# Vector-engine steady state rolled into a hardware loop, with per-producer gate semaphores, a four-group TensorE loop body and paired K/V staging copies

A Trainium2 kernel in Tile, reviewed for correctness before it was run.

## The reference

~~~python
import numpy as np
def setup_inputs():
    batch, heads, seq, dim = (8, 12, 1024, 64)
    return {'Q': np.random.randn(batch, heads, seq, dim).astype(np.float32), 'K': np.random.randn(batch, heads, seq, dim).astype(np.float32), 'V': np.random.randn(batch, heads, seq, dim).astype(np.float32), 'stride': 64}
def reference(Q: np.ndarray, K: np.ndarray, V: np.ndarray, stride: int) -> np.ndarray:
    batch, heads, seq, dim = Q.shape
    scale = 1.0 / np.sqrt(dim)
    result = np.zeros_like(V)
    for i in range(seq):
        attend_positions = np.arange(0, seq, stride)
        q = Q[:, :, i:i + 1, :].copy()
        k = K[:, :, attend_positions, :].copy()
        v = V[:, :, attend_positions, :].copy()
        scores = np.einsum('bhqd,bhkd->bhqk', q, k) * scale
        weights = np.exp(scores - np.max(scores, axis=-1, keepdims=True))
        weights = weights / (np.sum(weights, axis=-1, keepdims=True) + 1e-10)
        result[:, :, i, :] = np.einsum('bhqk,bhkd->bhqd', weights, v)[:, :, 0, :]
    return result.astype(np.float32)
import numpy as _np_drawn
_drawn = setup_inputs
def setup_inputs():
    _np_drawn.random.seed(228257001)
    return _drawn()
~~~

## The kernel before

This version passed the check below.

~~~python
import dataclasses
import math
from contextlib import ExitStack
import concourse.bass as bass
import concourse.tile as tile
from concourse import bass_utils, mybir
from concourse._compat import with_exitstack
FP32 = mybir.dt.float32
BF16 = mybir.dt.bfloat16
I16 = mybir.dt.int16
I32 = mybir.dt.int32
AF = mybir.ActivationFunctionType
ALU = mybir.AluOpType
def _ap_with(ap: bass.AP, new_ap, extra_offset: int = 0) -> bass.AP:
    return dataclasses.replace(
        ap, ap=[list(p) for p in new_ap], offset=ap.offset + extra_offset
    )
def _copy(nc, out: bass.AP, in_: bass.AP):
    sides = [
        mybir.BassSymbolicTensorAccessPattern(
            ap=side.ap, dtype=side.dtype, bass_ap=side,
            is_dma=True, for_custom_bir_dma=True,
        )
        for side in (in_, out)
    ]
    return nc.sync.add_instruction(
        mybir.InstDMACopy(
            name=nc.get_next_instruction_name(), engine=mybir.EngineType.SP,
            ins=sides[:1], outs=sides[1:], queue="qSPDynamicHW",
            mode="Copy",
        )
    )
class Program:
    ENGINES = ("PE", "DVE", "ACT", "POOL", "SP")
    def __init__(self, nc, tc):
        self.nc, self.tc, self.ops = nc, tc, []
        self.writer, self.readers = {}, {}
    def op(self, engine, fn, reads=(), writes=(), after=(), lane=None, gate=None, gates=(), looped=False, last=False):
        i = len(self.ops)
        deps, own = set(after), set()
        for k in reads:
            deps.add(self.writer.get(k))
            own.add(self.writer.get(k))
        for k in writes:
            deps.update(self.readers.get(k, ()))
            deps.add(self.writer.get(k))
            own.add(self.writer.get(k))
        deps.discard(None)
        for k in reads:
            self.readers.setdefault(k, []).append(i)
        for k in writes:
            self.writer[k], self.readers[k] = i, []
        self.ops.append(dict(
            engine=engine, fn=fn, lane=lane or engine, deps=deps, own=own,
            gate=gate, gates=gates, last=last, looped=looped or engine == "PE",
        ))
        return i
    def plan(self):
        known = {e: {} for e in self.ENGINES}
        before = {e: {} for e in self.ENGINES}
        signals = set()
        carriers = {}
        for i, o in enumerate(self.ops):
            if o["gate"]:
                carriers.setdefault(o["gate"], []).append(i)
        def learn(e, d):
            for k, v in self.ops[d]["done"].items():
                known[e][k] = max(known[e].get(k, -1), v)
        for i, o in enumerate(self.ops):
            e, waits, gate_waits = o["engine"], [], list(o["gates"])
            for gate, n in o["gates"]:
                assert carriers[gate][n - 1] < i, (i, gate, n)
                learn(e, carriers[gate][n - 1])
            for d in sorted(o["deps"], reverse=True):
                p = self.ops[d]
                if p["lane"] == e and (e == "PE" or d not in o["own"]):
                    continue
                if known[e].get(p["lane"], -1) >= d:
                    continue
                assert not o["looped"], ("needs more gates", i, e, d, p["lane"])
                while d is not None and self.ops[d]["gate"]:
                    later = (j for j in range(d + 1, i) if self.ops[j]["lane"] == p["lane"])
                    d = next(later, None)
                if d is None:
                    d = self.ops.index(p)
                    gate_waits.append((p["gate"], carriers[p["gate"]].index(d) + 1))
                else:
                    waits.append(d)
                learn(e, d)
            o["waits"], o["gates"] = waits, gate_waits
            signals.update(waits)
            done = dict(known[e])
            if o["lane"] == e:
                for k, v in before[e].items():
                    done[k] = max(done.get(k, -1), v)
                before[e] = done
            done[o["lane"]] = i
            o["done"] = done
        counts = {}
        for i, o in enumerate(self.ops):
            transfer = o["lane"] != o["engine"]
            o["step"] = 16 if transfer else int(i in signals or o["engine"] == "PE" or o["last"])
            if o["gate"]:
                assert not transfer and i not in signals, (i, o)
                o["step"] = 0
            assert o["step"] or o["gate"] or not o["looped"], (i, o)
            if o["step"]:
                counts[o["lane"]] = counts.get(o["lane"], 0) + o["step"]
            o["count"] = counts.get(o["lane"], 0)
        return counts, list(carriers)
    def emit(self, loops):
        nc = self.nc
        engines = {
            "PE": nc.tensor, "DVE": nc.vector, "ACT": nc.scalar,
            "POOL": nc.gpsimd, "SP": nc.sync,
        }
        counts, names = self.plan()
        sems = {lane: nc.alloc_semaphore(f"at_{lane}") for lane in counts}
        gates = {name: nc.alloc_semaphore(f"gate_{name}") for name in names}
        with self.tc.tile_critical(no_gpsimd_drain=True):
            for e, at in (("ACT", 0), ("DVE", 64), ("POOL", 64)):
                engines[e].addr_align(128, offset=at, max_nops=0)
            for o in self.ops:
                if o["looped"]:
                    continue
                for gate, n in o["gates"]:
                    engines[o["engine"]].wait_ge(gates[gate], n)
                for d in o["waits"]:
                    p = self.ops[d]
                    engines[o["engine"]].wait_ge(sems[p["lane"]], p["count"])
                r = o["fn"]()
                if o["gate"]:
                    r.then_inc(gates[o["gate"]], 1)
                elif o["step"]:
                    r.then_inc(sems[o["lane"]], o["step"])
            nc.sync.wait_ge(sems["ACT"], counts["ACT"])
            for loop in loops:
                loop(sems, gates)
        stores = [(sems[lane], n) for lane, n in counts.items() if lane.startswith("out")]
        return stores, [*sems.values(), *gates.values()]
@with_exitstack
def kernel_body(
    ctx: ExitStack,
    tc: tile.TileContext,
    Q: bass.AP,
    K: bass.AP,
    V: bass.AP,
    stride: int,
    out: bass.AP,
):
    nc = tc.nc
    B, H, S, D = Q.shape
    NK = S // stride
    scale = 1.0 / math.sqrt(D)
    P = 128
    HG = 4
    NG = B * H // HG
    NH = B * H
    NC = NG // 2
    SD = S * D
    NB = 16
    TURN = 2
    AHEAD = 3
    EPS = 1e-10
    assert NH == NG * HG == 96 and S == 1024 and D == 64 and NK == 16
    sb = ctx.enter_context(tc.tile_pool(name="sb", bufs=1))
    ps = ctx.enter_context(tc.tile_pool(name="ps", bufs=1, space=bass.MemoryType.PSUM))
    edge = sb.tile([P, 32], FP32, name="edge")
    big = sb.tile([P, NB, 32 * D], FP32, name="big")
    qb = [sb.tile([P, 32 * D], BF16, name=f"qb{i}") for i in range(4)]
    qt = [sb.tile([P, 32 * D], BF16, name=f"qt{i}") for i in range(2)]
    s_t = [sb.tile([P, 32, NK], FP32, name=f"s_t{i}") for i in range(2)]
    diff = [sb.tile([P, 32, NK], FP32, name=f"diff{i}") for i in range(2)]
    ex = [sb.tile([P, 32, NK + 1], FP32, name=f"ex{i}") for i in range(2)]
    w_n = [sb.tile([P, 32, NK], BF16, name=f"w_n{i}") for i in range(2)]
    w_t = [sb.tile([P, 8, 64], BF16, name=f"w_t{i}") for i in range(2)]
    top = [sb.tile([P, 32], FP32, name=f"top{i}") for i in range(2)]
    total = [sb.tile([P, 32], FP32, name=f"total{i}") for i in range(2)]
    rec = [sb.tile([P, 32], FP32, name=f"rec{i}") for i in range(2)]
    k_all = sb.tile([P, NG, 2, 2, 32], BF16, name="k_all")
    v_all = sb.tile([P, NG, 4, D], BF16, name="v_all")
    k_cur = [sb.tile([P, 2, 2, 32], BF16, name=f"k_cur{i}") for i in range(2)]
    v_cur = [sb.tile([P, 4, D], BF16, name=f"v_cur{i}") for i in range(2)]
    s_sel = sb.tile([P, 4], FP32, name="s_sel")
    identity = sb.tile([P, P], BF16, name="identity")
    perm_v = sb.tile([P, 2, 2, 2, 2, NK], BF16, name="perm_v")
    spare, later = big[:, NB - 1], big[:, NB - 2]
    k_raw = spare[:, 0 : NC * D].rearrange("p (n d) -> p n d", d=D)
    v_raw = spare[:, NC * D : 2 * NC * D].rearrange("p (n d) -> p n d", d=D)
    later_bf = later.bitcast(BF16)
    k_bf, k_r, v_bf, v_rep, v_rep2 = [
        later_bf[:, i * NC * D : (i + 1) * NC * D].rearrange("p (n d) -> p n d", d=D) for i in range(5)
    ]
    sc_ps = [ps.tile([P, 512], FP32, name=f"sc{i}") for i in range(2)]
    o_ps = [ps.tile([P, 2, 512], FP32, name=f"o{i}") for i in range(2)]
    prog = Program(nc, tc)
    op = prog.op
    def load(g):
        n, b = 32, g % NB
        over = {NB - 1: ["k_raw", "v_raw"], NB - 2: ["k_bf0", "k_bf1", "k_r", "v_bf", "v_rep0", "v_rep1"]}
        op("SP", lambda: _copy(
            nc, big[:, b], _ap_with(Q, [[HG * SD // n, n], [1, HG * SD // n]], g * HG * SD),
        ), writes=[f"b{b}a", f"b{b}b"] + (over.get(g) or []), lane=f"q{b}")
    def store(g, n):
        b = g % NB
        op("SP", lambda: send(g, n), lane="out8" if n < 2 and b % 2 else f"out{b // 2}",
           reads=[f"b{i % NB}{h}" for i in range(g, g + n) for h in "ab"])
    def send(g, n):
        o = big[:, g % NB : g % NB + n]
        return _copy(
            nc,
            _ap_with(out, [[16 * D, P], [2 * SD, 2 * n], [1, 16 * D]], g * HG * SD),
            _ap_with(o, [o.ap[0], [1, 1], [1, 32 * n * D]]),
        )
    def first_loads():
        def rows(name, tile_, src, i0, n, lane):
            op("SP", lambda: nc.sync.dma_start(tile_[:, i0 : i0 + n], _ap_with(
                src, [[stride * D, P], [2 * HG * SD, n], [1, D]], 2 * HG * SD * i0,
            )), writes=[name], lane=lane)
        op("SP", lambda: nc.sync.dma_start(big[:, 0], _ap_with(Q, [[32 * D, P], [1, 32 * D]])),
           writes=["b0a", "b0b"], lane="q0")
        rows("k_raw", k_raw, K, 0, NC, "out6")
        load(1)
        rows("v_raw", v_raw, V, 0, NC, "out7")
        for g in range(2, NB - 2):
            load(g)
    def constants():
        op("POOL", lambda: nc.gpsimd.memset(identity, 0.0), writes=["identity"])
        op("POOL", lambda: nc.gpsimd.affine_select(
            out=identity, in_=identity, compare_op=ALU.not_equal, fill=1.0, base=0,
            pattern=[[-1, P]], channel_multiplier=1,
        ), reads=["identity"], writes=["identity"])
        for c in range(2):
            for b in range(2):
                op("POOL", lambda c=c, b=b: nc.gpsimd.tensor_copy(
                    out=perm_v[:, c, b],
                    in_=_ap_with(
                        identity, [identity.ap[0], [0, 2], [32, 2], [1, NK]], 64 * c + 16 * b
                    ),
                ), reads=["identity"], writes=[f"perm{c}{b}"])
        op("DVE", lambda: nc.vector.memset(k_all, 0.0), writes=["k_zero"])
        for i in range(2):
            op("DVE", lambda i=i: nc.vector.memset(ex[i], EPS), writes=[f"ex{i}"])
        op("DVE", lambda: nc.vector.tensor_reduce(
            out=s_sel,
            in_=identity.rearrange("p (b e u k) -> p u e b k", b=2, e=2, u=2),
            op=ALU.max, axis=mybir.AxisListType.XY,
        ), reads=["identity"], writes=["s_sel"])
    def key_rows():
        op("ACT", lambda: nc.scalar.copy(k_bf[:, 0:6], k_raw[:, 0:6]), reads=["k_raw"], writes=["k_bf0"])
        op("POOL", lambda: nc.gpsimd.tensor_copy(out=k_bf[:, 6:], in_=k_raw[:, 6:]),
           reads=["k_raw"], writes=["k_bf1"])
        op("DVE", lambda: nc.vector.transpose(
            k_r.rearrange("p n d -> p (n d)").bitcast(I32), k_bf.rearrange("p n d -> p (n d)").bitcast(I32),
        ), reads=["k_bf0", "k_bf1"], writes=["k_r"])
    def keys(c, s, e):
        fn = nc.vector.tensor_copy if e == "DVE" else nc.scalar.copy
        src, b, u = 32 * (2 * c + s // 2), s % 2, s // 2
        op(e, lambda: fn(
            k_all[32 * s : 32 * s + 32, c::2, :, b, NK * u : NK * u + NK],
            k_r[src : src + 32].rearrange("p n (a k f) -> p a n f k", a=2, f=2)[:, b],
        ), reads=["k_r", "k_zero"], writes=[f"k{c}{s}"])
    def value_sums(n):
        for c in range(2):
            r = nc.tensor.matmul(
                o_ps[n][:, c, 0 : NC * D // 2],
                lhsT=perm_v[:, n].rearrange("p b e u k -> p (b e u k)"),
                rhs=v_bf[:, 6 * c : 6 * c + 6], start=True, stop=True,
            )
        return r
    def value_rows():
        op("POOL", lambda: nc.gpsimd.tensor_copy(out=v_bf, in_=v_raw), reads=["v_raw"],
           writes=["v_bf"], gate="stV")
        for n in range(2):
            op("PE", None, reads=["v_bf"] + [f"perm{n}{b}" for b in range(2)],
               writes=[f"o{n}"], gates=[("stV", 1)])
    def value_copy(n):
        to = (v_rep, v_rep2)[n]
        op("ACT", lambda: nc.scalar.copy(
            to.rearrange("p (c n) d -> p c (n d)", c=2), o_ps[n][:, :, 0 : NC * D // 2],
        ), reads=[f"o{n}"], writes=[f"v_rep{n}"], gate="ev")
    def value_blocks(n, xs):
        rep = (v_rep, v_rep2)[n]
        for x in xs:
            if n == 0:
                op("DVE", lambda x=x: nc.vector.tensor_scalar(
                    out=v_all[:, n::2, x], in0=rep, scalar1=s_sel[:, x : x + 1], scalar2=None,
                    op0=ALU.mult,
                ), reads=[f"v_rep{n}", "s_sel"], writes=[f"v_all{n}{x}"])
            else:
                op("ACT", lambda x=x: nc.scalar.activation(
                    out=v_all[:, n::2, x], in_=rep, func=AF.Copy, bias=0.0, scale=s_sel[:, x : x + 1],
                ), reads=[f"v_rep{n}", "s_sel"], writes=[f"v_all{n}{x}"])
    half = 16 * D
    def cast_a(g):
        q, b = big[:, g % NB], qb[g % 4]
        op("ACT", lambda: nc.scalar.copy(b[:, half:], q[:, half:]),
           reads=[f"b{g % NB}{h}" for h in "ab"], writes=[f"qb{g % 4}1"])
    def cast_p(g):
        q, b = big[:, g % NB], qb[g % 4]
        op("POOL", lambda: nc.gpsimd.tensor_copy(out=b[:, 0:half], in_=q[:, 0:half]),
           reads=[f"b{g % NB}{h}" for h in "ab"], writes=[f"qb{g % 4}0"])
    def turn_over(g):
        op("DVE", lambda: nc.vector.transpose(qt[g % 2].bitcast(I32), qb[g % 4].bitcast(I32)),
           reads=[f"qb{g % 4}0", f"qb{g % 4}1"], writes=[f"qt{g % 2}"], gate="turned")
    def place_k(g):
        op("POOL", lambda: nc.gpsimd.tensor_copy(
            out=k_cur[g % 2].rearrange("p f b x -> p (f b x)").bitcast(I32),
            in_=k_all[:, g].rearrange("p f b x -> p (f b x)").bitcast(I32),
        ), reads=["k_zero"] + [f"k{g % 2}{s}" for s in range(4)], writes=[f"k_cur{g % 2}"])
    def place_v(g):
        op("POOL", lambda: nc.gpsimd.tensor_copy(
            out=v_cur[g % 2].rearrange("p x d -> p (x d)").bitcast(I32),
            in_=v_all[:, g].rearrange("p x d -> p (x d)").bitcast(I32),
        ), reads=[f"v_all{g % 2}{x}" for x in range(4)], writes=[f"v_cur{g % 2}"])
    def scores(g):
        op("PE", None, reads=[f"qt{g % 2}", f"k_cur{g % 2}"], writes=[f"sc{g % 2}"],
           gates=[("turned", g + 1)])
    def spread(g):
        op("DVE", lambda: nc.vector.transpose(
            s_t[g % 2].rearrange("p n k -> p (n k)"), sc_ps[g % 2],
        ), reads=[f"sc{g % 2}"], writes=[f"s_t{g % 2}"])
    def maximum(g):
        op("DVE", lambda: nc.vector.tensor_reduce(
            out=top[g % 2], in_=s_t[g % 2], op=ALU.max, axis=mybir.AxisListType.X,
        ), reads=[f"s_t{g % 2}"], writes=[f"top{g % 2}"])
    def subtract(g):
        op("POOL", lambda: nc.gpsimd.tensor_tensor(
            out=diff[g % 2], in0=s_t[g % 2],
            in1=top[g % 2].unsqueeze(2).to_broadcast([P, 32, NK]), op=ALU.subtract,
        ), reads=[f"s_t{g % 2}", f"top{g % 2}"], writes=[f"diff{g % 2}"])
    def raise_(g):
        op("ACT", lambda: nc.scalar.activation(
            out=ex[g % 2][:, :, 0:NK], in_=diff[g % 2], func=AF.Exp, bias=0.0, scale=scale,
        ), reads=[f"diff{g % 2}"], writes=[f"ex{g % 2}"])
    def add_up(g):
        op("DVE", lambda: nc.vector.tensor_reduce(
            out=total[g % 2], in_=ex[g % 2], op=ALU.add, axis=mybir.AxisListType.X,
        ), reads=[f"ex{g % 2}"], writes=[f"total{g % 2}"])
    def invert(g):
        op("DVE", lambda: nc.vector.reciprocal(rec[g % 2], total[g % 2]),
           reads=[f"total{g % 2}"], writes=[f"rec{g % 2}"])
    def normalise(g):
        op("POOL", lambda: nc.gpsimd.tensor_tensor(
            out=w_n[g % 2], in0=ex[g % 2][:, :, 0:NK],
            in1=rec[g % 2].unsqueeze(2).to_broadcast([P, 32, NK]), op=ALU.mult,
        ), reads=[f"ex{g % 2}", f"rec{g % 2}"], writes=[f"w_n{g % 2}"])
    def weights_back(g):
        op("DVE", lambda: nc.vector.transpose(
            _ap_with(w_t[g % 2], [w_t[g % 2].ap[0], [64, 8], [1, 2], [2, 32]]),
            w_n[g % 2].rearrange("p n k -> p (n k)"),
        ), reads=[f"w_n{g % 2}"], writes=[f"w_t{g % 2}"], gate="wt")
    def outputs(g, h):
        op("PE", None, reads=[f"w_t{g % 2}", f"v_cur{g % 2}"], writes=[f"o{h}"],
           gates=[("ev", 2 * g + h + 1)] + ([("wt", g + 1)] if h == 0 else []))
    def evict(g, h):
        o = o_ps[h].rearrange("p c (t x d) -> p x (c t) d", t=2, d=D)
        to = big[:, g % NB].rearrange("p (x t d) -> p x t d", x=4, t=8)[:, :, 4 * h : 4 * h + 4]
        op("ACT", lambda: nc.scalar.copy(to, o), reads=[f"o{h}"], writes=[f"b{g % NB}{'ab'[h]}"],
           gate=None if g == NG - 1 else "ev")
    first_loads()
    constants()
    key_rows()
    for s in range(4):
        keys(0, s, "DVE" if s < 2 else "ACT")
    place_k(0)
    cast_a(0)
    cast_p(0)
    for s in range(4):
        keys(1, s, "DVE")
    turn_over(0)
    value_rows()
    place_k(1)
    scores(0)
    value_copy(0)
    cast_a(1)
    cast_p(1)
    value_copy(1)
    cast_a(2)
    value_blocks(0, range(2))
    order = [("S", 0, 1), ("S", 1, 1), ("S", 2, 2), ("L", 16, 1), ("L", 17, 1), ("S", 4, 2), ("L", 18, 1), ("L", 19, 1),
             ("S", 6, 2), ("L", 20, 1), ("L", 21, 1), ("S", 8, 2), ("L", 22, 1), ("L", 23, 1)]
    order += [("S", g, 2) for g in range(10, 22, 2)]
    def issue(done, flush=False):
        while order:
            kind, g, some = order[0]
            need = g + some - 1 if kind == "S" else g - NB + 1
            if not flush and need > done:
                return
            order.pop(0)
            if kind == "L":
                load(g)
            else:
                store(g, some)
    def on(f, g, *a):
        if 0 <= g < NG:
            f(g, *a)
    for n in range(NG + 4):
        on(evict, n - 3, 1)
        if n < NG:
            spread(n)
        if n == 0:
            maximum(n)
        on(turn_over, n + 1)
        if n == 0:
            value_blocks(0, range(2, 4))
        elif n < NG:
            maximum(n)
        on(add_up, n - 1)
        on(weights_back, n - 2)
        on(invert, n - 1)
        if n == NG - 1:
            for g in range(AHEAD):
                op("DVE", lambda: nc.vector.nop(), gate="turned")
        on(place_k, n + 2)
        on(cast_p, n + 2)
        if n < NG:
            subtract(n)
        on(place_v, n - 1)
        on(normalise, n - 1)
        if n + 1 < NG + AHEAD:
            scores(n + 1)
        for h in range(2):
            on(outputs, n - 2, h)
        on(cast_a, n + 3)
        if n < NG:
            raise_(n)
        if n < 2:
            value_blocks(1, range(2 * n, 2 * n + 2))
        if n == 1:
            load(NB - 2)
            load(NB - 1)
        on(evict, n - 2, 0)
        issue(n - 3 if n + 3 < NG else n - 4)
    issue(NG, flush=True)
    def pe_stream(sems, gates):
        pe = nc.tensor
        def score_products(g):
            for f in range(2):
                for e in range(2):
                    for b in range(2):
                        c = 2 * b + e
                        r = pe.matmul(
                            sc_ps[g % 2][32 * c : 32 * c + 32], lhsT=k_cur[g % 2][:, f, b],
                            rhs=_ap_with(
                                qt[g % 2], [qt[g % 2].ap[0], [D, 8], [16 * D, 2], [2, 32]],
                                extra_offset=8 * D * e + f,
                            ),
                            start=f == 0, stop=f == 1, tile_position=(0, 32 * c),
                        )
            r.then_inc(sems["PE"], 1)
        def output_products(g, h):
            for t in range(4):
                for b in range(2):
                    half_b = slice(64 * b, 64 * b + 64)
                    r = pe.matmul(
                        o_ps[h][half_b, t // 2, 256 * (t % 2) : 256 * (t % 2) + 256],
                        lhsT=w_t[g % 2][half_b, 4 * h + t],
                        rhs=v_cur[g % 2][half_b].rearrange("p x d -> p (x d)"),
                        start=True, stop=True, tile_position=(64 * b, 64 * b),
                    )
            r.then_inc(sems["PE"], 1)
        pe.wait_ge(gates["stV"], 1)
        for n in range(2):
            value_sums(n).then_inc(sems["PE"], 1)
        for g in range(AHEAD):
            pe.wait_ge(gates["turned"], g + 1)
            score_products(g)
        with pe.Fori(0, NG // TURN):
            for j in range(TURN):
                pe.wait_ge(gates["turned"], j + AHEAD + 1)
                score_products(j + AHEAD)
                for h in range(2):
                    pe.wait_ge(gates["ev"], 2 * j + h + 1)
                    if h == 0:
                        pe.wait_ge(gates["wt"], j + 1)
                    output_products(j, h)
            for name, n in (("turned", 1), ("wt", 1), ("ev", 2)):
                pe.sem_inc(gates[name], -n * TURN)
    pending, sems = prog.emit([pe_stream])
    with tc.tile_critical(sync_engine=mybir.EngineType.Pool, no_gpsimd_drain=True) as landed:
        for sem, n in pending:
            nc.gpsimd.wait_ge(sem, n)
        nc.clear_and_free_semaphores(sems)
    tc.no_sync_barrier()
    end = send(NG - 2, 2)
    tc.declare_no_dep(end.ins, landed, reason="waits for the older stores alone")
_INS = ['Q', 'K', 'V', 'stride']
_OUTS = [((8, 12, 1024, 64), 'float32')]
_NUMBERS = {'stride': 64}
def kernel(**inputs):
    import numpy as _np
    import concourse.bacc as _bacc
    import concourse.tile as _tile
    from concourse import mybir as _mybir
    from concourse.bass_utils import run_bass_kernel_spmd as _run
    nc = _bacc.Bacc("TRN2", target_bir_lowering=False, num_devices=1)
    arrays, args = {}, []
    for name in _INS:
        if name in _NUMBERS:
            args.append(_NUMBERS[name])
            continue
        a = _np.ascontiguousarray(inputs[name])
        if a.dtype.kind in "iu":
            a = a.astype(_np.int64)
        arrays[f"in_{name}_dram"] = a
        args.append(nc.dram_tensor(f"in_{name}_dram", a.shape, _mybir.dt.from_np(a.dtype), kind="ExternalInput").ap())
    for i, (shape, dtype) in enumerate(_OUTS):
        dt = _mybir.dt.from_np(_np.dtype(dtype))
        args.append(nc.dram_tensor(f"out_{i}_dram", shape, dt, kind="ExternalOutput").ap())
    with _tile.TileContext(nc) as tc:
        kernel_body(tc, *args)
    r = _run(nc, [arrays], core_ids=[0])
    got = tuple(r.results[0][f"out_{i}_dram"] for i in range(len(_OUTS)))
    return got[0]
~~~

## The change

The change replaces twenty unrolled Vector iterations (n = 2 to 21) with a five-trip `dve.Fori` whose body covers four groups, so the Vector instruction stream shrinks. Each input the loop waits for gets its own counting gate (`sc`, `qa`, `qp`, `ex`, `wn`, `own`), which the loop lowers at the end of a trip so that its wait values stay constant. The last Vector iterations are marked `late` and emitted after the loop with their waits reduced by 20. The TensorE loop grows to four groups per trip, and the K and V staging copies handle two groups at once in four-slot rings.

~~~diff
--- before.py
+++ after.py
@@ -34,9 +34,9 @@
     ENGINES = ("PE", "DVE", "ACT", "POOL", "SP")
     def __init__(self, nc, tc):
         self.nc, self.tc, self.ops = nc, tc, []
         self.writer, self.readers = {}, {}
-    def op(self, engine, fn, reads=(), writes=(), after=(), lane=None, gate=None, gates=(), looped=False, last=False):
+    def op(self, engine, fn, reads=(), writes=(), after=(), lane=None, gate=None, gates=(), looped=False, late=False, last=False):
         i = len(self.ops)
         deps, own = set(after), set()
         for k in reads:
             deps.add(self.writer.get(k))
@@ -51,9 +51,9 @@
         for k in writes:
             self.writer[k], self.readers[k] = i, []
         self.ops.append(dict(
             engine=engine, fn=fn, lane=lane or engine, deps=deps, own=own,
-            gate=gate, gates=gates, last=last, looped=looped or engine == "PE",
+            gate=gate, gates=gates, last=last, late=late, looped=looped or engine == "PE",
         ))
         return i
     def plan(self):
         known = {e: {} for e in self.ENGINES}
@@ -98,42 +98,48 @@
             o["done"] = done
         counts = {}
         for i, o in enumerate(self.ops):
             transfer = o["lane"] != o["engine"]
-            o["step"] = 16 if transfer else int(i in signals or o["engine"] == "PE" or o["last"])
+            o["step"] = 16 if transfer else int(i in signals or o["looped"] or o["last"])
             if o["gate"]:
                 assert not transfer and i not in signals, (i, o)
                 o["step"] = 0
             assert o["step"] or o["gate"] or not o["looped"], (i, o)
             if o["step"]:
                 counts[o["lane"]] = counts.get(o["lane"], 0) + o["step"]
             o["count"] = counts.get(o["lane"], 0)
         return counts, list(carriers)
+    def put(self, o, sems, gates, less):
+        engine = self.engines[o["engine"]]
+        for gate, n in o["gates"]:
+            engine.wait_ge(gates[gate], n - less.get(gate, 0))
+        for d in o["waits"]:
+            p = self.ops[d]
+            engine.wait_ge(sems[p["lane"]], p["count"])
+        r = o["fn"]()
+        if o["gate"]:
+            r.then_inc(gates[o["gate"]], 1)
+        elif o["step"]:
+            r.then_inc(sems[o["lane"]], o["step"])
+    def rest(self, sems, gates, less):
+        for o in self.ops:
+            if o["late"]:
+                self.put(o, sems, gates, less)
     def emit(self, loops):
         nc = self.nc
-        engines = {
+        engines = self.engines = {
             "PE": nc.tensor, "DVE": nc.vector, "ACT": nc.scalar,
             "POOL": nc.gpsimd, "SP": nc.sync,
         }
         counts, names = self.plan()
         sems = {lane: nc.alloc_semaphore(f"at_{lane}") for lane in counts}
         gates = {name: nc.alloc_semaphore(f"gate_{name}") for name in names}
         with self.tc.tile_critical(no_gpsimd_drain=True):
-            for e, at in (("ACT", 0), ("DVE", 64), ("POOL", 64)):
+            for e, at in (("ACT", 0), ("DVE", 0), ("POOL", 112)):
                 engines[e].addr_align(128, offset=at, max_nops=0)
             for o in self.ops:
-                if o["looped"]:
-                    continue
-                for gate, n in o["gates"]:
-                    engines[o["engine"]].wait_ge(gates[gate], n)
-                for d in o["waits"]:
-                    p = self.ops[d]
-                    engines[o["engine"]].wait_ge(sems[p["lane"]], p["count"])
-                r = o["fn"]()
-                if o["gate"]:
-                    r.then_inc(gates[o["gate"]], 1)
-                elif o["step"]:
-                    r.then_inc(sems[o["lane"]], o["step"])
+                if not o["looped"] and not o["late"]:
+                    self.put(o, sems, gates, {})
             nc.sync.wait_ge(sems["ACT"], counts["ACT"])
             for loop in loops:
                 loop(sems, gates)
         stores = [(sems[lane], n) for lane, n in counts.items() if lane.startswith("out")]
@@ -158,9 +164,10 @@
     NH = B * H
     NC = NG // 2
     SD = S * D
     NB = 16
-    TURN = 2
+    TURN = 4
+    FIRST, LAST, ROUNDS = 2, 22, 4
     AHEAD = 3
     EPS = 1e-10
     assert NH == NG * HG == 96 and S == 1024 and D == 64 and NK == 16
     sb = ctx.enter_context(tc.tile_pool(name="sb", bufs=1))
@@ -178,10 +185,12 @@
     total = [sb.tile([P, 32], FP32, name=f"total{i}") for i in range(2)]
     rec = [sb.tile([P, 32], FP32, name=f"rec{i}") for i in range(2)]
     k_all = sb.tile([P, NG, 2, 2, 32], BF16, name="k_all")
     v_all = sb.tile([P, NG, 4, D], BF16, name="v_all")
-    k_cur = [sb.tile([P, 2, 2, 32], BF16, name=f"k_cur{i}") for i in range(2)]
-    v_cur = [sb.tile([P, 4, D], BF16, name=f"v_cur{i}") for i in range(2)]
+    k_two = [sb.tile([P, 2, 2, 2, 32], BF16, name=f"k_two{i}") for i in range(2)]
+    v_two = [sb.tile([P, 2, 4, D], BF16, name=f"v_two{i}") for i in range(2)]
+    k_cur = [k_two[i // 2][:, i % 2] for i in range(4)]
+    v_cur = [v_two[i // 2][:, i % 2] for i in range(4)]
     s_sel = sb.tile([P, 4], FP32, name="s_sel")
     identity = sb.tile([P, P], BF16, name="identity")
     perm_v = sb.tile([P, 2, 2, 2, 2, NK], BF16, name="perm_v")
     spare, later = big[:, NB - 1], big[:, NB - 2]
@@ -294,65 +303,86 @@
     half = 16 * D
     def cast_a(g):
         q, b = big[:, g % NB], qb[g % 4]
         op("ACT", lambda: nc.scalar.copy(b[:, half:], q[:, half:]),
-           reads=[f"b{g % NB}{h}" for h in "ab"], writes=[f"qb{g % 4}1"])
+           reads=[f"b{g % NB}{h}" for h in "ab"], writes=[f"qb{g % 4}1"], gate="qa")
     def cast_p(g):
         q, b = big[:, g % NB], qb[g % 4]
         op("POOL", lambda: nc.gpsimd.tensor_copy(out=b[:, 0:half], in_=q[:, 0:half]),
-           reads=[f"b{g % NB}{h}" for h in "ab"], writes=[f"qb{g % 4}0"])
-    def turn_over(g):
-        op("DVE", lambda: nc.vector.transpose(qt[g % 2].bitcast(I32), qb[g % 4].bitcast(I32)),
-           reads=[f"qb{g % 4}0", f"qb{g % 4}1"], writes=[f"qt{g % 2}"], gate="turned")
+           reads=[f"b{g % NB}{h}" for h in "ab"], writes=[f"qb{g % 4}0"], gate="qp")
+    def turn(g):
+        return nc.vector.transpose(qt[g % 2].bitcast(I32), qb[g % 4].bitcast(I32))
+    def turn_over(g, **how):
+        op("DVE", lambda: turn(g), reads=[f"qb{g % 4}0", f"qb{g % 4}1"], writes=[f"qt{g % 2}"],
+           gate="turned", gates=[("qa", g + 1), ("qp", g + 1)], **how)
+    def place(to, from_, g, n, needs, writes):
+        dims = " ".join("pgabx"[: len(to.shape)])
+        flat = f"{dims} -> p ({dims[2:]})"
+        op("POOL", lambda: nc.gpsimd.tensor_copy(
+            out=to[:, g % 4 % 2 : g % 4 % 2 + n].rearrange(flat).bitcast(I32),
+            in_=from_[:, g : g + n].rearrange(flat).bitcast(I32),
+        ), reads=needs, writes=writes)
+    def pair(g):
+        return 1 if g < 2 else 0 if g % 2 else 2
     def place_k(g):
-        op("POOL", lambda: nc.gpsimd.tensor_copy(
-            out=k_cur[g % 2].rearrange("p f b x -> p (f b x)").bitcast(I32),
-            in_=k_all[:, g].rearrange("p f b x -> p (f b x)").bitcast(I32),
-        ), reads=["k_zero"] + [f"k{g % 2}{s}" for s in range(4)], writes=[f"k_cur{g % 2}"])
+        n = pair(g)
+        if n:
+            place(k_two[g % 4 // 2], k_all, g, n,
+                  ["k_zero"] + [f"k{i % 2}{s}" for i in range(g, g + n) for s in range(4)],
+                  [f"k_cur{i % 4}" for i in range(g, g + n)])
     def place_v(g):
-        op("POOL", lambda: nc.gpsimd.tensor_copy(
-            out=v_cur[g % 2].rearrange("p x d -> p (x d)").bitcast(I32),
-            in_=v_all[:, g].rearrange("p x d -> p (x d)").bitcast(I32),
-        ), reads=[f"v_all{g % 2}{x}" for x in range(4)], writes=[f"v_cur{g % 2}"])
+        n = pair(g)
+        if n:
+            place(v_two[g % 4 // 2], v_all, g, n,
+                  [f"v_all{i % 2}{x}" for i in range(g, g + n) for x in range(4)],
+                  [f"v_cur{i % 4}" for i in range(g, g + n)])
     def scores(g):
-        op("PE", None, reads=[f"qt{g % 2}", f"k_cur{g % 2}"], writes=[f"sc{g % 2}"],
-           gates=[("turned", g + 1)])
-    def spread(g):
-        op("DVE", lambda: nc.vector.transpose(
-            s_t[g % 2].rearrange("p n k -> p (n k)"), sc_ps[g % 2],
-        ), reads=[f"sc{g % 2}"], writes=[f"s_t{g % 2}"])
-    def maximum(g):
-        op("DVE", lambda: nc.vector.tensor_reduce(
-            out=top[g % 2], in_=s_t[g % 2], op=ALU.max, axis=mybir.AxisListType.X,
-        ), reads=[f"s_t{g % 2}"], writes=[f"top{g % 2}"])
+        op("PE", None, reads=[f"qt{g % 2}", f"k_cur{g % 4}"], writes=[f"sc{g % 2}"],
+           gates=[("turned", g + 1)], gate="sc")
+    def lay(g):
+        return nc.vector.transpose(s_t[g % 2].rearrange("p n k -> p (n k)"), sc_ps[g % 2])
+    def spread(g, **how):
+        op("DVE", lambda: lay(g), reads=[f"sc{g % 2}"], writes=[f"s_t{g % 2}"],
+           gate="own" if how.get("looped") else None, gates=[("sc", g + 1)], **how)
+    def highest(g):
+        return nc.vector.tensor_reduce(out=top[g % 2], in_=s_t[g % 2], op=ALU.max, axis=mybir.AxisListType.X)
+    def maximum(g, **how):
+        op("DVE", lambda: highest(g), reads=[f"s_t{g % 2}"], writes=[f"top{g % 2}"],
+           gates=[("own", 2 * (g - FIRST) + 1)] if how.get("looped") else [], **how)
     def subtract(g):
         op("POOL", lambda: nc.gpsimd.tensor_tensor(
             out=diff[g % 2], in0=s_t[g % 2],
             in1=top[g % 2].unsqueeze(2).to_broadcast([P, 32, NK]), op=ALU.subtract,
         ), reads=[f"s_t{g % 2}", f"top{g % 2}"], writes=[f"diff{g % 2}"])
     def raise_(g):
         op("ACT", lambda: nc.scalar.activation(
             out=ex[g % 2][:, :, 0:NK], in_=diff[g % 2], func=AF.Exp, bias=0.0, scale=scale,
-        ), reads=[f"diff{g % 2}"], writes=[f"ex{g % 2}"])
-    def add_up(g):
-        op("DVE", lambda: nc.vector.tensor_reduce(
-            out=total[g % 2], in_=ex[g % 2], op=ALU.add, axis=mybir.AxisListType.X,
-        ), reads=[f"ex{g % 2}"], writes=[f"total{g % 2}"])
-    def invert(g):
-        op("DVE", lambda: nc.vector.reciprocal(rec[g % 2], total[g % 2]),
-           reads=[f"total{g % 2}"], writes=[f"rec{g % 2}"])
+        ), reads=[f"diff{g % 2}"], writes=[f"ex{g % 2}"], gate="ex")
+    def sums(g):
+        return nc.vector.tensor_reduce(out=total[g % 2], in_=ex[g % 2], op=ALU.add, axis=mybir.AxisListType.X)
+    def add_up(g, **how):
+        op("DVE", lambda: sums(g), reads=[f"ex{g % 2}"], writes=[f"total{g % 2}"],
+           gate="own" if how.get("looped") else None, gates=[("ex", g + 1)], **how)
+    def inverse(g):
+        return nc.vector.reciprocal(rec[g % 2], total[g % 2])
+    def invert(g, **how):
+        op("DVE", lambda: inverse(g), reads=[f"total{g % 2}"], writes=[f"rec{g % 2}"],
+           gates=[("own", 2 * (g + 1 - FIRST) + 2)] if how.get("looped") else [], **how)
     def normalise(g):
         op("POOL", lambda: nc.gpsimd.tensor_tensor(
             out=w_n[g % 2], in0=ex[g % 2][:, :, 0:NK],
             in1=rec[g % 2].unsqueeze(2).to_broadcast([P, 32, NK]), op=ALU.mult,
-        ), reads=[f"ex{g % 2}", f"rec{g % 2}"], writes=[f"w_n{g % 2}"])
-    def weights_back(g):
-        op("DVE", lambda: nc.vector.transpose(
+        ), reads=[f"ex{g % 2}", f"rec{g % 2}"], writes=[f"w_n{g % 2}"], gate="wn")
+    def back(g):
+        return nc.vector.transpose(
             _ap_with(w_t[g % 2], [w_t[g % 2].ap[0], [64, 8], [1, 2], [2, 32]]),
             w_n[g % 2].rearrange("p n k -> p (n k)"),
-        ), reads=[f"w_n{g % 2}"], writes=[f"w_t{g % 2}"], gate="wt")
+        )
+    def weights_back(g, **how):
+        op("DVE", lambda: back(g), reads=[f"w_n{g % 2}"], writes=[f"w_t{g % 2}"], gate="wt",
+           gates=[("wn", g + 1)], **how)
     def outputs(g, h):
-        op("PE", None, reads=[f"w_t{g % 2}", f"v_cur{g % 2}"], writes=[f"o{h}"],
+        op("PE", None, reads=[f"w_t{g % 2}", f"v_cur{g % 4}"], writes=[f"o{h}"],
            gates=[("ev", 2 * g + h + 1)] + ([("wt", g + 1)] if h == 0 else []))
     def evict(g, h):
         o = o_ps[h].rearrange("p c (t x d) -> p x (c t) d", t=2, d=D)
         to = big[:, g % NB].rearrange("p (x t d) -> p x t d", x=4, t=8)[:, :, 4 * h : 4 * h + 4]
@@ -391,28 +421,29 @@
             if kind == "L":
                 load(g)
             else:
                 store(g, some)
-    def on(f, g, *a):
+    def on(f, g, *a, **how):
         if 0 <= g < NG:
-            f(g, *a)
+            f(g, *a, **how)
     for n in range(NG + 4):
+        how = dict(looped=FIRST <= n < LAST, late=n >= LAST)
         on(evict, n - 3, 1)
         if n < NG:
-            spread(n)
+            spread(n, **how)
         if n == 0:
             maximum(n)
-        on(turn_over, n + 1)
+        on(turn_over, n + 1, **how)
         if n == 0:
             value_blocks(0, range(2, 4))
         elif n < NG:
-            maximum(n)
-        on(add_up, n - 1)
-        on(weights_back, n - 2)
-        on(invert, n - 1)
+            maximum(n, **how)
+        on(add_up, n - 1, **how)
+        on(weights_back, n - 2, **how)
+        on(invert, n - 1, **how)
         if n == NG - 1:
             for g in range(AHEAD):
-                op("DVE", lambda: nc.vector.nop(), gate="turned")
+                op("DVE", lambda: nc.vector.nop(), gate="turned", late=True)
         on(place_k, n + 2)
         on(cast_p, n + 2)
         if n < NG:
             subtract(n)
@@ -440,24 +471,24 @@
                 for e in range(2):
                     for b in range(2):
                         c = 2 * b + e
                         r = pe.matmul(
-                            sc_ps[g % 2][32 * c : 32 * c + 32], lhsT=k_cur[g % 2][:, f, b],
+                            sc_ps[g % 2][32 * c : 32 * c + 32], lhsT=k_cur[g % 4][:, f, b],
                             rhs=_ap_with(
                                 qt[g % 2], [qt[g % 2].ap[0], [D, 8], [16 * D, 2], [2, 32]],
                                 extra_offset=8 * D * e + f,
                             ),
                             start=f == 0, stop=f == 1, tile_position=(0, 32 * c),
                         )
-            r.then_inc(sems["PE"], 1)
+            r.then_inc(gates["sc"], 1)
         def output_products(g, h):
             for t in range(4):
                 for b in range(2):
                     half_b = slice(64 * b, 64 * b + 64)
                     r = pe.matmul(
                         o_ps[h][half_b, t // 2, 256 * (t % 2) : 256 * (t % 2) + 256],
                         lhsT=w_t[g % 2][half_b, 4 * h + t],
-                        rhs=v_cur[g % 2][half_b].rearrange("p x d -> p (x d)"),
+                        rhs=v_cur[g % 4][half_b].rearrange("p x d -> p (x d)"),
                         start=True, stop=True, tile_position=(64 * b, 64 * b),
                     )
             r.then_inc(sems["PE"], 1)
         pe.wait_ge(gates["stV"], 1)
@@ -476,9 +507,31 @@
                         pe.wait_ge(gates["wt"], j + 1)
                     output_products(j, h)
             for name, n in (("turned", 1), ("wt", 1), ("ev", 2)):
                 pe.sem_inc(gates[name], -n * TURN)
-    pending, sems = prog.emit([pe_stream])
+    def dve_stream(sems, gates):
+        dve = nc.vector
+        with dve.Fori(0, (LAST - FIRST) // ROUNDS):
+            for j in range(ROUNDS):
+                g = FIRST + j
+                dve.wait_ge(gates["sc"], g + 1)
+                lay(g).then_inc(gates["own"], 1)
+                dve.wait_ge(gates["qa"], g + 2)
+                dve.wait_ge(gates["qp"], g + 2)
+                turn(g + 1).then_inc(gates["turned"], 1)
+                dve.wait_ge(gates["own"], 2 * j + 1)
+                highest(g).then_inc(sems["DVE"], 1)
+                dve.wait_ge(gates["ex"], g)
+                sums(g - 1).then_inc(gates["own"], 1)
+                dve.wait_ge(gates["wn"], g - 1)
+                back(g - 2).then_inc(gates["wt"], 1)
+                dve.wait_ge(gates["own"], 2 * j + 2)
+                inverse(g - 1).then_inc(sems["DVE"], 1)
+            for name in ("sc", "qa", "qp", "ex", "wn"):
+                dve.sem_inc(gates[name], -ROUNDS)
+            dve.sem_inc(gates["own"], -2 * ROUNDS)
+        prog.rest(sems, gates, {name: LAST - FIRST for name in ("sc", "qa", "qp", "ex", "wn")})
+    pending, sems = prog.emit([dve_stream, pe_stream])
     with tc.tile_critical(sync_engine=mybir.EngineType.Pool, no_gpsimd_drain=True) as landed:
         for sem, n in pending:
             nc.gpsimd.wait_ge(sem, n)
         nc.clear_and_free_semaphores(sems)
~~~

## The check

The check is the build for the chip, then a run in the instruction-level simulator with its race detector on. The run must end, and the outputs must be finite and agree with the reference within bounds. The ways it can end:

A. it passes
B. a data race: two accesses to the same memory (SBUF, PSUM or DRAM) that nothing orders, a PSUM bank conflict among them
C. a semaphore race: a wait that different increments can meet, or an increment or clear that is not ordered with a wait and can change what the wait sees
D. deadlock or hang: instructions wait on each other for ever, whether the build finds the cycle, the simulator stops, or the run times out
E. NaN or inf turns up in an output or on the way
F. wrong values: finite, but they differ from the reference by more than the check allows
G. a read of memory that was never written or still holds another tile's data, or an access out of bounds
H. the build refuses the kernel: no space, an operand or instruction that the hardware rules do not allow, or a check of the builder such as low-precision accumulation
I. the chip stops the program with an error

## The review, before the run

**DVE loop counts (safe).** For g = 2..5 the body waits `sc` ≥ 3..6, `qa` and `qp` ≥ 4..7, `ex` ≥ 2..5 and `wn` ≥ 1..4. Each gate drops by 4 per trip, 20 in all, which matches `less`. `own` gains 8 per trip, the last wait is `2 * j + 2` = 8, and then 8 is removed. `maximum` and `invert` each add one to `at_DVE`, in the order `plan` counts them.

**PE loop counts (safe for PE).** `turned` waits are 4..7, `wt` 1..4 and `ev` 1..8, lowered by 4, 4 and 8. There are 24 turns plus 3 nops for 27 score groups.

**Ring reuse (safe).** All ring sizes (2 and 4) divide ROUNDS = TURN = 4. `place_k(4)` overwrites slots 0 and 1, whose readers `scores(0)` and `scores(1)` are already known to POOL through `subtract(1)`. `place_v` overwrites slots whose readers, `outputs`, are likewise already known to POOL through `subtract`.

**"needs more gates" assertion (safe).** Every dependence of the looped `spread`, `turn_over`, `maximum`, `add_up`, `weights_back` and `invert` is covered by a listed gate or by what its producer already knew.

**Shapes and values (safe).** `place` flattens matching contiguous slices of `k_two`/`k_all` and `v_two`/`v_all`. Arithmetic, dtypes, PSUM tiles and the `EPS` column are unchanged.

**Least trusted place: which ACT ops still signal `at_ACT`.** When an op depends on a gated op, `plan` moves the wait to the next ungated op of that lane. If there is none, it runs `gate_waits.append((p["gate"], carriers[p["gate"]].index(d) + 1))`. That is an absolute count on a gate.

In the version before, `cast_a` and `raise_` were ungated, so a store needing `evict` (gate `ev`) resolved to one of them, or for `store(20,2)` to the ungated `evict(23, 0)`. Now `cast_a` has `gate="qa"`, `raise_` has `gate="ex"`, and `evict` has `ev` for every g < 23. After the `value_blocks(1, ...)` ops at n = 1, ACT has no ungated op until `evict(23, 0)` at n = 25.

The prologue also falls into this path. `value_blocks(0, …)` on DVE waits `ev` ≥ 1, and `value_blocks(1, …)` on ACT waits `ev` ≥ 2. Both precede PE's first subtraction by dependence, so they are harmless.

The SP stores are not harmless. `ev` carriers are the two `value_copy` ops and then the evictions, so `evict(g, h)` is number 2g + h + 3:

- `store(0,1)` at n = 3 needs `evict(0,1)`: SP waits `ev` ≥ 4.
- `store(1,1)` at n = 4: SP waits `ev` ≥ 6.
- `store(2,2)` at n = 6 needs `evict(3,1)`: SP waits `ev` ≥ 10.
- `store(4,2)`: `ev` ≥ 14, and so on up to 42 for `store(18,2)`.

`put` gets `{}` as `less` for these ops, so the values stay absolute. PE, however, runs `pe.sem_inc(gates[name], -n * TURN)`, which takes 8 from `ev` each trip.

Trip 1 ends right after `output_products(3, 1)` is issued. At that point `ev` is 8 or 9, because `evict(3,1)` still has to wait for those matmuls and copy 1024 elements per partition. The gate drops to 0 or 1 and reaches 2 after that eviction. Later trips repeat the same range, so 10 is not reached. Even if the subtraction lagged, 14 lies outside the range.

SP is in order, so it stops at `store(2,2)`, before `load(16)`. `cast_a(16)` and `cast_p(16)` then wait for Q rows that never arrive. ACT and POOL stop, and the DVE loop, the PE loop and the final `nc.sync.wait_ge(sems["ACT"], …)` starve.

**Competing label.** SP's satisfied waits on `ev` ≥ 4 and ≥ 6 are not ordered with PE's subtraction, so the race detector could complain about the semaphore before the stall shows. The permanent stall is certain from the counts; the detector's complaint is not.

Chances: A 4%, B 2%, C 26%, D 62%, E 1%, F 1%, G 1%, H 2%, I 1%.
Forecast: D

## The result

The version failed with a semaphore race.

~~~text
SemaphoreRace: PE (I-846) decrements semaphore 134:gate_ev from 8 to 0 and is not ordered after SP (I-257)'s wait for it >= 4, which this update can make false again: on hardware the wait may pass before that, after it, or never.
~~~

## The repair

A later version passed the same check. Against the failing version:

~~~diff
--- before.py
+++ after.py
@@ -304,16 +304,16 @@
     def cast_a(g):
         q, b = big[:, g % NB], qb[g % 4]
         op("ACT", lambda: nc.scalar.copy(b[:, half:], q[:, half:]),
-           reads=[f"b{g % NB}{h}" for h in "ab"], writes=[f"qb{g % 4}1"], gate="qa")
+           reads=[f"b{g % NB}{h}" for h in "ab"], writes=[f"qb{g % 4}1"])
     def cast_p(g):
         q, b = big[:, g % NB], qb[g % 4]
         op("POOL", lambda: nc.gpsimd.tensor_copy(out=b[:, 0:half], in_=q[:, 0:half]),
-           reads=[f"b{g % NB}{h}" for h in "ab"], writes=[f"qb{g % 4}0"], gate="qp")
+           reads=[f"b{g % NB}{h}" for h in "ab"] + [f"qb{g % 4}1"] * (g > FIRST), writes=[f"qb{g % 4}0"], gate="qp")
     def turn(g):
         return nc.vector.transpose(qt[g % 2].bitcast(I32), qb[g % 4].bitcast(I32))
     def turn_over(g, **how):
         op("DVE", lambda: turn(g), reads=[f"qb{g % 4}0", f"qb{g % 4}1"], writes=[f"qt{g % 2}"],
-           gate="turned", gates=[("qa", g + 1), ("qp", g + 1)], **how)
+           gate="turned", gates=[("qp", g + 1)], **how)
     def place(to, from_, g, n, needs, writes):
         dims = " ".join("pgabx"[: len(to.shape)])
         flat = f"{dims} -> p ({dims[2:]})"
@@ -356,12 +356,12 @@
     def raise_(g):
         op("ACT", lambda: nc.scalar.activation(
             out=ex[g % 2][:, :, 0:NK], in_=diff[g % 2], func=AF.Exp, bias=0.0, scale=scale,
-        ), reads=[f"diff{g % 2}"], writes=[f"ex{g % 2}"], gate="ex")
+        ), reads=[f"diff{g % 2}"], writes=[f"ex{g % 2}"], gate="ex" if g < LAST - 1 else None)
     def sums(g):
         return nc.vector.tensor_reduce(out=total[g % 2], in_=ex[g % 2], op=ALU.add, axis=mybir.AxisListType.X)
     def add_up(g, **how):
         op("DVE", lambda: sums(g), reads=[f"ex{g % 2}"], writes=[f"total{g % 2}"],
-           gate="own" if how.get("looped") else None, gates=[("ex", g + 1)], **how)
+           gate="own" if how.get("looped") else None, gates=[("ex", g + 1)] if g < LAST - 1 else [], **how)
     def inverse(g):
         return nc.vector.reciprocal(rec[g % 2], total[g % 2])
     def invert(g, **how):
@@ -515,7 +515,6 @@
                 g = FIRST + j
                 dve.wait_ge(gates["sc"], g + 1)
                 lay(g).then_inc(gates["own"], 1)
-                dve.wait_ge(gates["qa"], g + 2)
                 dve.wait_ge(gates["qp"], g + 2)
                 turn(g + 1).then_inc(gates["turned"], 1)
                 dve.wait_ge(gates["own"], 2 * j + 1)
@@ -526,10 +525,10 @@
                 back(g - 2).then_inc(gates["wt"], 1)
                 dve.wait_ge(gates["own"], 2 * j + 2)
                 inverse(g - 1).then_inc(sems["DVE"], 1)
-            for name in ("sc", "qa", "qp", "ex", "wn"):
+            for name in ("sc", "qp", "ex", "wn"):
                 dve.sem_inc(gates[name], -ROUNDS)
             dve.sem_inc(gates["own"], -2 * ROUNDS)
-        prog.rest(sems, gates, {name: LAST - FIRST for name in ("sc", "qa", "qp", "ex", "wn")})
+        prog.rest(sems, gates, {name: LAST - FIRST for name in ("sc", "qp", "ex", "wn")})
     pending, sems = prog.emit([dve_stream, pe_stream])
     with tc.tile_critical(sync_engine=mybir.EngineType.Pool, no_gpsimd_drain=True) as landed:
         for sem, n in pending:
~~~

## Which parts matter

Each of these was run through the same check:

- the repair without its part at lines 311 to 311 (from `reads=[f"b{g % NB}{h}" for h in "ab"], writes=[f"qb{g % 4}0"], gate="q`) of the failing version: passed the check
- only the part of the repair at lines 311 to 311 (from `reads=[f"b{g % NB}{h}" for h in "ab"], writes=[f"qb{g % 4}0"], gate="q`) of the failing version: failed with a semaphore race ("SemaphoreRace: DVE (I-653) decrements semaphore 129:gate_qa from 9 to 5 and is not ordered after Pool (I-278)'s wait for it >= 8, which this update can make false again: on hardware the wait may pass before that, after it, or never.")
- only the part of the repair at lines 359 to 359 (from `), reads=[f"diff{g % 2}"], writes=[f"ex{g % 2}"], gate="ex")`) of the failing version: was refused by the build ("IndexError: list index out of range /   line 565, in kernel: kernel_body(tc, *args) /   line 533, in kernel_body: pending, sems = prog.emit([dve_stream, pe_stream])")
- the repair without its part at lines 359 to 359 (from `), reads=[f"diff{g % 2}"], writes=[f"ex{g % 2}"], gate="ex")`) of the failing version: deadlocked ("DeadlockException: Deadlock detected! / simulate(): machine quiescent with 5 timeline(s) still parked — deadlock: /   core 0 I-578: parked on SemWait { wait: SyncWait { sync_type: semaphore, id: 133, ant_name: Some("gate_ev"), wait_mode: sem_ge_imm, wait_value: Some(42), wait_reg: None }, receive_overhead_ns: 0 }")
- the repair without its part at lines 364 to 364 (from `gate="own" if how.get("looped") else None, gates=[("ex", g + 1)], **ho`) of the failing version: was refused by the build ("IndexError: list index out of range /   line 564, in kernel: kernel_body(tc, *args) /   line 532, in kernel_body: pending, sems = prog.emit([dve_stream, pe_stream])")
- only the part of the repair at lines 316 to 316 (from `gate="turned", gates=[("qa", g + 1), ("qp", g + 1)], **how)`) of the failing version: failed with a semaphore race, as before

## Why

The fault is that SP's store waits ended up on a semaphore that the TensorE loop lowers. The change gave `cast_a` the gate `"qa"` and `raise_` the gate `"ex"`. `evict` already had gate `"ev"` for every group but the last.

When an op depends on a gated op, `plan` walks to the next ungated op of the same lane. If there is none before the dependent op, it falls back to `gate_waits.append((p["gate"], carriers[p["gate"]].index(d) + 1))`, an absolute count on the gate. Before the change, the stores found an ungated ACT op after the eviction (a `cast_a` or `raise_`, and `evict(23, 0)` for `store(20,2)`) and waited on `at_ACT`, which no loop lowers. After it, ACT has no ungated op from the last `value_blocks(1, ...)` at n = 1 until `evict(23, 0)` at n = 25.

The two `value_copy` ops are carriers 1 and 2 of `ev`, and `evict(g, h)` is carrier 2g + h + 3. `store(0,1)` needs `evict(0,1)`, so SP waits for `ev` >= 4. That is the wait in the message.

PE's first trip waits for `ev` up to 2·3 + 1 + 1 = 8, then runs `pe.sem_inc(gates[name], -n * TURN)` with 2·4 = 8. This is "from 8 to 0". Nothing in that trip makes PE wait for SP to have passed `store(0,1)`. The first later op that needs SP beyond that point is `cast_a(16)`, which reads the rows of `load(16)` and stands at n = 13. The update can therefore make the wait false again.

The repair works as follows.

- **`cast_a` loses its gate.** The stores again find an ungated ACT op after each eviction and wait on `at_ACT`. This holds up to `cast_a(23)` at n = 20, which covers `store(16,2)`. Dropping `("qa", g + 1)` and the `qa` lines of the loop follows from it. No run removes the `cast_a` gate alone. The line 316 part alone fails as before.
- **`raise_` is ungated from g = LAST - 1 = 21.** After n = 20 there is no more `cast_a`, so `store(18,2)`, issued at n = 23, needs `raise_(22)` as its carrier. Without this part the run deadlocks on `gate_ev` with wait value 42, which is 2·19 + 1 + 3, the number of `evict(19,1)`.
- **`add_up` asks for `ex` only below group 21.** Otherwise `add_up(21)` looks for carrier 22 of a list of 21. The repair without this part, and the `raise_` part alone, both give the IndexError.
- **The extra read in `cast_p` (line 311) is not needed.** The repair passes without it. By the code, DVE already knows `cast_a(g)`: `add_up(g - 3)` at n = g - 2 waits for `raise_(g - 3)`, which follows `cast_a(g)` on ACT.

Line 311 alone shows the same fault on another gate. Pool's `cast_p` then depends on a `cast_a` that still carries `qa`, and gets an absolute wait on `gate_qa`, which DVE lowers from 9 to 5.

This is a cure: the stores now wait on a count that no loop lowers.

The evidence does not show what the failing version would do if the detector had not stopped it. By count, `store(2,2)` waits for `ev` >= 10, and after the subtraction to 0 the gate keeps to a range that PE cuts by 8 each trip, so SP should stall (not run). The deadlock at 42 is the same kind of stall for a single remaining store.

## On a chip

By the code's arithmetic it would do harm: SP's waits for `ev` at 14 and upward sit above what the gate can reach once PE lowers it by 8 per trip, and the wait at 10 would need `evict(3,1)` to finish before PE's subtraction, so the stores and the loads behind them would stall. The Trainium skill's "Debugging Trainium Hangs" names an unsatisfiable semaphore wait as a cause of hangs. No chip run is shown.

## The review in hindsight

The review named the cause exactly: the ungated ACT ops gone, the fallback to absolute counts on `ev`, PE's subtraction of 8, and SP's unordered waits at 4 and 6. It then chose D, with C at 26%.

The step that went wrong is the ranking: "The permanent stall is certain from the counts; the detector's complaint is not." The question was what appears first. The stall shows only when the machine goes quiet, after SP reaches `store(2,2)`. The lowering comes at the end of PE's first trip.

The review had already written that the satisfied waits "are not ordered with PE's subtraction". Asking what PE waits for in trip 1 would have settled it. It waits for `turned`, `ev` and `wt`, and none of these depends on SP having passed `store(0,1)`, because `load(16)` is not consumed until n = 13. With the detector on, that is a semaphore race before it is a deadlock.

## What to carry to other kernels

When a loop lowers a semaphore at the end of a trip, list every wait on it from every engine, including waits that a helper generates. Each that a lowering can make false again must be ordered with that lowering, either before it or after it with its count reduced to match, and straight-line waits with absolute counts on it are suspect. Putting a gate on an op also removes it as a carrier for other ops' waits, so check what those waits fall back to, up to the tail, where the ungated ops run out. When such a count would both race and stall, the race detector can stop the run at the first lowering, before the deadlock shows.
